# A change to a kernel

A Trainium2 kernel in Tile. Each change is traced through the code before it is run; then its result is given, and at the end why.

## The inputs

From the reference program:

~~~python
D_MODEL = 1024
BATCH = 1
SEQ = 512
DEPTH = 1
DEC_BATCH = 8
DEC_SEQ = 8
PAST_LEN = 4096
PAGE_SIZE = 128
N_HEADS_A = 8
HEAD_DK = 128
HEAD_DV = 128
D_QK = N_HEADS_A * HEAD_DK
D_VA = N_HEADS_A * HEAD_DV
D_CONV = 2 * D_QK + D_VA
CONV_W = 4
DELTA_CHUNK = 64
MLP_CHUNK = 128
N_GROUPS_B = 8
D_B = 1024
GROUP_DIM_B = D_B // N_GROUPS_B
D_FF = ((8 * D_MODEL // 3 + 255) // 256) * 256
SPLIT_POINTS = (D_CONV,
                D_CONV + D_VA,
                D_CONV + D_VA + N_HEADS_A,
                D_CONV + D_VA + 2 * N_HEADS_A,
                D_CONV + D_VA + 2 * N_HEADS_A + 2 * D_B)
D_IN = D_CONV + D_VA + 2 * N_HEADS_A + 2 * D_B + 2 * D_MODEL
kernel_name = "hybrid_gdn_chunkmlp_decoder_step"
_drawn_inputs = setup_inputs
def setup_inputs(seed: int = 0) -> dict:
    key = jax.random.key(seed)
    ks = jax.random.split(key, 24)
    f32 = jnp.float32
    def nrm(k, shape, scale):
        return jax.random.normal(k, shape, f32) * scale
    def gain(k, shape):
        return 1.0 + 0.05 * jax.random.normal(k, shape, f32)
    dt = jax.random.uniform(ks[8], (DEPTH, N_HEADS_A), f32, 0.001, 0.1)
    return {
        "x_prompt": nrm(ks[0], (BATCH, SEQ, D_MODEL), 1.0),
        "x_sample": nrm(ks[1], (DEC_BATCH, DEC_SEQ, D_MODEL), 1.0),
        "state_delta": nrm(ks[2], (DEPTH, DEC_BATCH, N_HEADS_A, HEAD_DK, HEAD_DV), 0.1),
        "state_conv": nrm(ks[3], (DEPTH, DEC_BATCH, CONV_W - 1, D_CONV), 1.0),
        "norm_pre_mix": gain(ks[4], (DEPTH, D_MODEL)),
        "w_in": nrm(ks[5], (DEPTH, D_MODEL, D_IN), D_MODEL ** -0.5),
        "conv_w": nrm(ks[6], (DEPTH, CONV_W, D_CONV), CONV_W ** -0.5),
        "a_log": jnp.log(jax.random.uniform(ks[7], (DEPTH, N_HEADS_A), f32, 1.0, 16.0)),
        "dt_bias": jnp.log(jnp.expm1(dt)),
        "delta_norm_w": gain(ks[9], (DEPTH, HEAD_DV)),
        "sgu_ln_w": gain(ks[10], (DEPTH, D_B)),
        "sgu_ln_b": nrm(ks[11], (DEPTH, D_B), 0.02),
        "w_spatial": nrm(ks[12], (DEPTH, N_GROUPS_B, MLP_CHUNK, MLP_CHUNK), MLP_CHUNK ** -0.5),
        "b_spatial": 1.0 + 0.1 * jax.random.normal(ks[13], (DEPTH, N_GROUPS_B, MLP_CHUNK), f32),
        "w_proj_a": nrm(ks[14], (DEPTH, D_VA, D_MODEL), D_VA ** -0.5),
        "w_proj_b": nrm(ks[15], (DEPTH, D_B, D_MODEL), D_B ** -0.5),
        "w_out": nrm(ks[16], (DEPTH, D_MODEL, D_MODEL), D_MODEL ** -0.5),
        "norm_post_mix": gain(ks[17], (DEPTH, D_MODEL)),
        "norm_pre_ffn": gain(ks[18], (DEPTH, D_MODEL)),
        "w_ffn_in": nrm(ks[19], (DEPTH, D_MODEL, 2 * D_FF), D_MODEL ** -0.5),
        "w_ffn_out": nrm(ks[20], (DEPTH, D_FF, D_MODEL), D_FF ** -0.5),
        "norm_post_ffn": gain(ks[21], (DEPTH, D_MODEL)),
    }
def setup_inputs(seed=0):
    import zlib
    import numpy as np
    out = dict(_drawn_inputs(seed))
    spreads = {}
    factors = {'sgu_ln_b': 2.835}
    for name, (base, spread) in spreads.items():
        noise = np.random.default_rng([zlib.crc32(name.encode()), seed]).standard_normal(out[name].shape)
        drawn = base * np.exp(spread * noise) if base else spread * noise
        out[name] = __import__('jax').numpy.asarray(drawn.astype(out[name].dtype))
    for name, factor in factors.items():
        out[name] = (out[name] * factor).astype(out[name].dtype)
    return out
~~~

## The kernel

This version passes the check below. Parts that the changes do not touch are left out, as marked.

~~~python
from contextlib import ExitStack
import concourse.bass as bass
import concourse.tile as tile
from concourse import mybir
F32 = mybir.dt.float32
F32R = mybir.dt.float32r
BF16 = mybir.dt.bfloat16
AF = mybir.ActivationFunctionType
ALU = mybir.AluOpType
P = 128
D = 1024
KT = 8
NS = 64
NP = 512
T = NS + NP
HALF = T // 2
H = 8
DFF = 2816
FT = DFF // P
NB = 32
EPS = 1e-6
C_Q, C_K, C_V, C_Z, C_AB, C_U, C_VM, C_GA, C_GB = 0, 1024, 2048, 3072, 4096, 4112, 5136, 6160, 7184
CONSTS = ["ident", "ones", "triu", "mneg", "triu_s", "ones_s", "mneg_s", "tril_s", "seqm", "seqm4"]
# ... lines 24 to 51 left out
HOST_CONSTS, CONST_OFF = _host_consts()
def tcol(t):
    return (0, NS) if t == 0 else (NS + P * (t - 1), P)
def build(tc, I, O):
    with ExitStack() as ctx:
        _build(ctx, tc, I, O)
def _build(ctx, tc, I, O):
    nc = tc.nc
    V, S, G, TE = nc.vector, nc.scalar, nc.gpsimd, nc.tensor
    ld = nc.sync.dma_start
    st = nc.gpsimd.dma_start
    x_p, x_s = I["x_prompt"][0], I["x_sample"].rearrange("s t d -> (s t) d")
    w_in = I["w_in"][0]
    def pool(name, bufs, **kw):
        return tc.tile_pool(name=name, bufs=bufs, **kw)
# ... lines 67 to 73 left out
    def mmt():
        return mm.tile([P, 512], F32, name="mmps", tag="mmps")
    def bank():
        return pg.tile([P, 512], F32, name="bank", tag="bank")
    def ev(w=T):
        return evp.tile([P, 603], F32, name="ev", tag="ev")[:, :w]
    def tt(out, a, b, op):
        V.tensor_tensor(out=out, in0=a, in1=b, op=op)
    def stt(out, a, s, b, op0, op1):
        V.scalar_tensor_tensor(out=out, in0=a, scalar=s, in1=b, op0=op0, op1=op1)
    def ts(out, a, s1, op0, s2=None, op1=None):
        if op1 is None:
            V.tensor_scalar(out=out, in0=a, scalar1=s1, scalar2=None, op0=op0)
        else:
            V.tensor_scalar(out=out, in0=a, scalar1=s1, scalar2=s2, op0=op0, op1=op1)
    def act(out, a, f, scale=1.0, accum=None):
        S.activation(out=out, in_=a, func=f, scale=scale, accum_out=accum)
    def rsqrt(out, a, eps, tmp, root=None):
        ts(a, a, eps, ALU.add)
        act(out, a, AF.Sqrt)
        V.reciprocal(out=out, in_=out)
        tt(tmp, out, out, ALU.mult)
        tt(tmp, tmp, a, ALU.mult)
        ts(tmp, tmp, -0.5, ALU.mult, 1.5, ALU.add)
        tt(out, out, tmp, ALU.mult)
        if root is not None:
            tt(root, out, a, ALU.mult)
    con = cst.tile([P, HOST_CONSTS.shape[1]], F32, name="con")
    def c(n):
        o, (r, w) = CONST_OFF[n]
        return con[:r, o:o + w]
    ident = c("ident")
# ... lines 106 to 108 left out
    for t in range(5):
        _, n = tcol(t)
        xt0[t] = p0.tile([P, D], F32, name=f"xt{t}", tag="xt")
        ld(out=xt0[t][:n], in_=x_s if t == 0 else x_p[(t - 1) * P:t * P])
        if t == 0:
            ld(out=con, in_=I["consts"])
    NROW = 121
    feat = p0.tile([P, P], F32, name="feat", bufs=1)
# ... lines 117 to 120 left out
    ps = bank()
    TE.transpose(ps[:, 0:113], feat[0:113], ident[0:113, 0:113])
    fcol = cst.tile([P, 113], F32, name="fcol")
    V.tensor_copy(fcol, ps[:, 0:113])
    def convc(tap, tile_i):
        return fcol[:, tap * 24 + tile_i:tap * 24 + tile_i + 1]
    def npm(k):
        return fcol[:, 96 + k:97 + k]
    def npf(k):
        return fcol[:, 104 + k:105 + k]
    dnw = fcol[:, 112:113]
    dtb = cst.tile([P, 2, H], F32, name="dtb")
    st(out=dtb[:, 0], in_=I["dt_bias"][0].partition_broadcast(P))
    st(out=dtb[:, 1], in_=I["a_log"][0].partition_broadcast(P))
    def norm_tile(src, n, junk, sm):
        src = src if isinstance(src, list) else [src]
        w = D // len(src)
        ss = sm.tile([P, 5], F32, name="ss", tag="ss")
        for q, a in enumerate(src):
            act(junk[:n, q * w:(q + 1) * w], a[:n], AF.Square, scale=1.0 / 32.0, accum=ss[:n, 3 * q:3 * q + 1])
        if len(src) == 2:
            tt(ss[:n, 0:1], ss[:n, 0:1], ss[:n, 3:4], ALU.add)
        rsqrt(ss[:n, 1:2], ss[:n, 0:1], EPS, ss[:n, 2:3])
        return ss[:, 1:2]
    def split_fm(src, t, hi, lo, wcol):
        o, n = tcol(t)
        for q in range(2):
            ps = bank()
            for j in range(4):
                k = 4 * q + j
                TE.transpose(ps[:, j * P:j * P + n], src[:n, k * P:(k + 1) * P], ident[:n, :n])
            for j in range(4):
                k = 4 * q + j
                act(hi[k][:, o:o + n], ps[:, j * P:j * P + n], AF.Copy, scale=wcol(k))
                stt(lo[k][:, o:o + n], ps[:, j * P:j * P + n], wcol(k), hi[k][:, o:o + n], ALU.mult, ALU.subtract)
    def fm_tiles(p, nm, tag, n=KT):
        hi = [p.tile([P, T], F32R, name=f"{nm}h{k}", tag=tag) for k in range(n)]
        lo = [p.tile([P, T], F32R, name=f"{nm}l{k}", tag=tag) for k in range(n)]
        return hi, lo
    xh, xl = fm_tiles(xk, "x", "xk")
    for t in range(5):
        _, n = tcol(t)
        junk = p0.tile([P, D], F32, name="junk", tag="junk", bufs=1)
        r = norm_tile(xt0[t], n, junk, p0)
        xs = p0.tile([P, D], F32, name="xs", tag="xs", bufs=2)
# ... lines 166 to 168 left out
    def wsplit(raw, hi, lo):
        S.copy(out=hi, in_=raw)
        tt(lo, raw, hi, ALU.subtract)
    def wunit(w, col, k0, nk):
        raw = wp.tile([P, KT, P], F32, name="wraw", tag="wraw", bufs=2)
        ld(out=raw[:, :nk], in_=w[k0 * P:(k0 + nk) * P, col:col + P].rearrange("(k p) m -> p k m", p=P))
        hi = wp.tile([P, KT, P], F32R, name="whi", tag="whi")
        lo = wp.tile([P, KT, P], F32R, name="wlo", tag="wlo")
        wsplit(raw[:, :nk], hi[:, :nk], lo[:, :nk])
        return hi, lo
    def fm(w, col, hi, lo, evac, nk=KT):
        def part(ps, hf, wh, wl, k0, n):
            for j in range(n):
                k = k0 + j
                for i, (a, b) in enumerate(((wh, hi), (wh, lo), (wl, hi))):
                    TE.matmul(ps[:, :HALF], lhsT=a[:, j, :], rhs=b[k][:, hf * HALF:(hf + 1) * HALF],
                              start=(k == 0 and i == 0), stop=(k == nk - 1 and i == 2))
        pss = [mmt(), mmt()]
        for k0 in range(0, nk, KT):
            n = min(KT, nk - k0)
            wh, wl = wunit(w, col, k0, n)
            for hf in range(2):
                part(pss[hf], hf, wh, wl, k0, n)
                if k0 + n == nk:
                    evac(hf, pss[hf], slice(hf * HALF, (hf + 1) * HALF))
    def split(src, hi, lo):
        S.copy(out=hi, in_=src)
        tt(lo, src, hi, ALU.subtract)
    gbd = dr.tile([KT, P, T], F32, name="gbd")
    gad = dr.tile([KT, P, T], F32, name="gad")
    pgd = dr.tile([KT, P, T], F32, name="pgd")
    def gate(col, dst, m):
        sg = ev()
        fm(w_in, col + m * P, xh, xl, lambda hf, ps, sl: act(sg[:, sl], ps[:, :HALF], AF.Sigmoid))
        st(out=dst[m], in_=sg)
    NGB = 4
    for m in range(NGB):
# ... lines 206 to 208 left out
    vtm = gv.tile([P, 5, D], F32, name="vtm")
    wst = gv.tile([P, 8, P], F32, name="wst")
    wbt = gv.tile([NS, 8, NS], F32, name="wbt")
    bsp = gv.tile([P, 8, P], F32, name="bsp")
    st(out=bsp.rearrange("p g i -> p (g i)"),
       in_=I["b_spatial"].rearrange("l g i -> l (g i)")[0].partition_broadcast(P))
    ab = cst.tile([P, 5, 16], F32, name="ab")
    NV = 1040
    CH = ((0, 346), (346, 694), (694, 1040))
    pw = ExitStack()
    wv = pw.enter_context(pool("wv", 1))
    lnw = wv.tile([P, 2, D], F32, name="lnw")
# ... lines 221 to 223 left out
    for k in range(KT):
        raw = wv.tile([P, NV], F32, name="vraw", tag="vraw", bufs=2)
        ld(out=raw[:, 0:D], in_=w_in[k * P:(k + 1) * P, C_VM:C_VM + D])
        ld(out=raw[:, D:NV], in_=w_in[k * P:(k + 1) * P, C_AB:C_AB + 16])
        hi = wv.tile([P, NV], F32R, name=f"vh{k}")
        lo = wv.tile([P, NV], F32R, name=f"vl{k}")
# ... lines 230 to 232 left out
    for t in range(5):
# ... lines 234 to 246 left out
        bs = wv.tile([P, 2, 6], F32, name="bs", tag="bs", bufs=2)
        mv = wv.tile([P, 4], F32, name="mv", tag="mv", bufs=2)
        for q in range(2):
            V.bn_stats(out=bs[:n, q], in_=vt[:, q * 512:(q + 1) * 512])
        V.bn_aggr(out=mv[:n, 0:2], in_=bs[:n])
# ... lines 252 to 259 left out
    wsn = wv.tile([P, 8, P], F32, name="wsn")
    st(out=wsn, in_=I["w_spatial"][0].rearrange("g i j -> i g j"))
    wbn = wv.tile([NS, 8, 8], F32, name="wbn")
    for s in range(8):
        st(out=wbn[s * 8:(s + 1) * 8], in_=I["w_spatial"][0, :, 0:8, 0:8].rearrange("g i j -> i g j"))
    wbe = wv.tile([NS, 8, NS], F32, name="wbe")
# ... lines 266 to 269 left out
        ps = bank()
# ... lines 271 to 274 left out
    ps = bank()
# ... lines 276 to 281 left out
    def okt(nm, dt=F32):
        return ok.tile([P, T], dt, name=nm, tag="ok")
    gat = cst.tile([P, 12, 5, H], F32, name="gat")
    X, E1, Z, Z2, GL, BETA, GC, EGN, EKD, SSK, SSQ, SSO = (gat[:, i] for i in range(12))
    a_, b_ = ab[:, :, 0:H], ab[:, :, H:16]
    def bc5(x):
        return x.unsqueeze(1).broadcast_to([P, 5, H])
    tt(X, a_, bc5(dtb[:, 0]), ALU.add)
    stt(E1, X, -1.0, X, ALU.mult, ALU.max)
    act(E1, E1, AF.Exp, scale=-1.0)
    ts(Z, E1, 2.0, ALU.add)
    V.reciprocal(out=Z, in_=Z)
# ... lines 294 to 304 left out
    act(BETA, b_, AF.Exp, scale=-1.0)
    ts(BETA, BETA, 1.0, ALU.add)
    V.reciprocal(out=BETA, in_=BETA)
    G.memset(gat[:, 6:12], 1.0)
    gm_s = cst.tile([NS, 8, H], F32, name="gm_s")
    tt(gm_s, GL[:NS, 0].unsqueeze(1).broadcast_to([NS, 8, H]), c("seqm").unsqueeze(2).broadcast_to([NS, 8, H]),
       ALU.mult)
    ps = bank()
# ... lines 313 to 324 left out
    EGL = cst.tile([P, 4, H], F32, name="egl")
    EGS = cst.tile([P, 8, H], F32, name="egs")
# ... lines 327 to 332 left out
    ps = bank()
# ... lines 334 to 336 left out
    gcd = dr.tile([H, T], F32, name="gcd")
# ... lines 338 to 340 left out
    obh, obl = [], []
    for g in range(8):
        ug = ev()
        fm(w_in, C_U + g * P, xh, xl, lambda hf, ps, sl: act(ug[:, sl], ps[:, :HALF], AF.Gelu))
        pm = bank()
        for cc in range(4):
            TE.matmul(pm[:, cc * P:(cc + 1) * P], lhsT=vtm[:, 1 + cc, g * P:(g + 1) * P], rhs=wst[:, g],
                      start=True, stop=True)
        pss = bank()
        TE.matmul(pss[:, :NS], lhsT=vtm[:NS, 0, g * P:(g + 1) * P], rhs=wbt[:, g], start=True, stop=True)
# ... lines 351 to 361 left out
    for m in range(KT):
        sg = ev()
        if m < NGB:
            ld(out=sg, in_=gbd[m])
        def evac(hf, ps, sl):
            if m < NGB:
                tt(sg[:, sl], ps[:, :HALF], sg[:, sl], ALU.mult)
            else:
                S.copy(out=sg[:, sl], in_=ps[:, :HALF])
        fm(I["w_proj_b"][0], m * P, obh, obl, evac)
        st(out=pgd[m], in_=sg)
    gd = ExitStack()
    dp = gd.enter_context(pool("dp", 1))
    HG = 4
    def dt_(shape, nm, bufs=1, dt=F32):
        return dp.tile(shape, dt, name=nm, tag=nm, bufs=bufs)
# ... lines 378 to 381 left out
        ps = bank()
# ... lines 383 to 385 left out
    NM = 4 * HG
    XT = dt_([P, NM, P], "XT")
    XS = dt_([NS, HG, NS], "XS")
    XH = dt_([P, NM, NS], "XH")
    ZT = dt_([P, 8 * 136], "ZT")
    PRE = [dt_([P, 611], f"pre{i}") for i in range(2)]
    for z in [XT, XS, XH, ZT] + [p_[:, 0:3] for p_ in PRE]:
        G.memset(z, 0.0)
    oF = [None] * H
    def v4(a):
        return a.rearrange("p (a b) -> p a b", b=P)
    def ck(cc):
        return slice(NS + cc * P, NS + (cc + 1) * P)
    def jk():
        return dt_([P, P], "jk", 2, BF16)
    def qkv(h0, F, part, hh):
        ti = part * 8 + h0 + hh
        pre = PRE[ti % 2]
        sv = pre[:, 515:603].rearrange("p (s e) -> p s e", e=11)
        V.tensor_copy(sv[:, :, 0:3], sct[:, ti].rearrange("p (s e) -> p s e", e=3))
        psc = []
        def evac(hf, ps, sl):
            if hf == 0:
                S.copy(out=sv[:, :, 3:11], in_=ps[:, :NS].rearrange("p (s e) -> p s e", e=8))
                S.copy(out=pre[:, 3:227], in_=ps[:, NS:HALF])
            else:
                S.copy(out=pre[:, 227:515], in_=ps[:, :HALF])
                psc.append(ps[:27, 320:448])
        fm(w_in, ti * P, xh, xl, evac)
        psc = psc[0]
        lv = dt_([P, 27], "lv", 1)
        V.tensor_copy(lv.rearrange("p (q e) -> p q e", e=3),
                      pre[:, 512:611].rearrange("p (q e) -> p q e", e=11)[:, :, 0:3])
        TE.transpose(psc, lv, ident)
        acc = ev(603)
        act(acc[:, 0:600], pre[:, 0:600], AF.Copy, scale=convc(0, ti))
        for tap in range(1, 4):
            stt(acc[:, 0:600], pre[:, tap:tap + 600], convc(tap, ti), acc[:, 0:600], ALU.mult, ALU.add)
        f = okt(f"f{part}_{h0 + hh}")
        act(f[:, NS:], acc[:, 0:512], AF.Silu)
        act(f[:, :NS].rearrange("p (s e) -> p s e", e=8),
            acc[:, 515:603].rearrange("p (s e) -> p s e", e=11)[:, :, 0:8], AF.Silu)
        F[part, hh] = f
        csn = dt_([27, P], "csn", 1)
        V.tensor_copy(csn, psc)
        f0 = part * D + (h0 + hh) * P
        st(out=O["sc_p"][0, 0][:, f0:f0 + P], in_=csn[0:3])
        st(out=O["sc_s"][0].rearrange("s r f -> (s r) f")[:, f0:f0 + P], in_=csn[3:27])
    class Delta:
        pass
    def delta(h0):
        F = {}
        hs = range(HG)
        sel = lambda a: a[:, :, h0:h0 + HG]
        Kd, Vp, an = {}, {}, {}
        L = Delta()
        def key_tiles():
            return [lambda hh=hh: qkv(h0, F, 1, hh) for hh in hs]
        def alloc():
            L.Kds = dt_([NS, HG, P], "Kds")
            L.sm = sm = dt_([P, 13, 5, HG], "sm", 1)
            L.smf = sm.rearrange("p a t h -> p a (t h)")
            L.IRK, L.FQ = sm[:, 6], sm[:, 7]
            L.CC, L.SCL, L.TMP, L.TM2 = (sm[:, i] for i in (8, 9, 10, 11))
            L.at = dt_([P, NM, P], "at")
            L.ats = dt_([NS, HG, NS], "rq")
            L.vo = dt_([P, HG, P], "vo")
            L.Vps, L.oS = L.vo[:NS], L.vo[NS:P]
            L.ans = dt_([NS, HG, NS], "ans")
        def decay(hh):
            h = h0 + hh
            gcr = ev()
            st(out=gcr, in_=gcd[h].partition_broadcast(P))
            de = ev()
            stt(de[:NS, :NS], gcr[:NS, :NS], GC[:NS, 0, h:h + 1], c("mneg_s"), ALU.subtract, ALU.min)
            for cc in range(4):
                stt(de[:, ck(cc)], gcr[:, ck(cc)], GC[:, 1 + cc, h:h + 1], c("mneg"), ALU.subtract, ALU.min)
            act(de[:NS, :NS], de[:NS, :NS], AF.Exp)
            act(de[:, NS:], de[:, NS:], AF.Exp)
            return gcr, de
        def prep_k(hh):
            h = h0 + hh
            ps = bank()
            TE.transpose(ps[:NS, 0:P], F[1, hh][:, :NS], ident)
            act(jk()[:NS], ps[:NS, 0:P], AF.Square, accum=SSK[:NS, 0, h:h + 1])
            ts(L.Kds[:, hh], ps[:NS, 0:P], EKD[:NS, 0, h:h + 1], ALU.mult)
            tp = bank()
            for cc in range(4):
                TE.transpose(tp[:, cc * P:(cc + 1) * P], F[1, hh][:, ck(cc)], ident)
            for cc in range(4):
                act(jk(), tp[:, cc * P:(cc + 1) * P], AF.Square, accum=SSK[:, 1 + cc, h:h + 1])
            Kd[hh] = dt_([P, 4, P], "Kd", HG)
            tt(Kd[hh], v4(tp), EKD[:, 1:5, h:h + 1].broadcast_to([P, 4, P]), ALU.mult)
        def norm_k():
            V.tensor_copy(L.sm[:, 0], sel(SSK))
            rsqrt(L.smf[:, 2], L.smf[:, 0], EPS, L.smf[:, 4], L.smf[:, 6])
            tt(L.CC, L.sm[:, 2], L.sm[:, 2], ALU.mult)
            tt(L.CC, L.CC, sel(BETA), ALU.mult)
        def gram(hh):
            _, de = decay(hh)
            pgs = bank()
            TE.matmul(pgs[:NS, 0:NS], lhsT=F[1, hh][:, :NS], rhs=F[1, hh][:, :NS], start=True, stop=True)
            stt(L.ats[:, hh], pgs[:NS, 0:NS], L.CC[:NS, 0, hh:hh + 1], de[:NS, :NS], ALU.mult, ALU.mult)
            pk = bank()
            for cc in range(4):
                TE.matmul(pk[:, cc * P:(cc + 1) * P], lhsT=F[1, hh][:, ck(cc)], rhs=F[1, hh][:, ck(cc)],
                          start=True, stop=True)
            for cc in range(4):
                stt(L.at[:, hh * 4 + cc], pk[:, cc * P:(cc + 1) * P], L.CC[:, 1 + cc, hh:hh + 1], de[:, ck(cc)],
                    ALU.mult, ALU.mult)
        def invert():
            at, ats = L.at, L.ats
            NE = NM * 4 + 2 * HG
            d1 = dr.tile([NE, NB, NB], F32, name=f"d1_{h0}")
            d2 = dr.tile([2, NE, NB, NB], F32, name=f"d2_{h0}")
# ... lines 501 to 562 left out
            for q in range(0, NM, 8):
                pp = bank().rearrange("p (m c) -> p m c", c=NS)
                for m in range(8):
                    TE.matmul(pp[0:64, m], lhsT=p2[64:P, q + m], rhs=XT[64:P, q + m, 64:P], start=True, stop=True)
                ts(XT[0:64, q:q + 8, 64:P], pp[0:64], -1.0, ALU.mult)
            yield
        def val(hh):
            qkv(h0, F, 2, hh)
            ps = bank()
            TE.transpose(ps[:NS, 0:P], F[2, hh][:, :NS], ident)
            ts(L.Vps[:, hh], ps[:NS, 0:P], L.IRK[:NS, 0, hh:hh + 1], ALU.mult)
            tv = bank()
            for cc in range(4):
                TE.transpose(tv[:, cc * P:(cc + 1) * P], F[2, hh][:, ck(cc)], ident)
            Vp[hh] = dt_([P, 4, P], "Vp", HG)
            tt(Vp[hh], v4(tv), L.IRK[:, 1:5, hh:hh + 1].broadcast_to([P, 4, P]), ALU.mult)
        def query(hh):
            h = h0 + hh
            qkv(h0, F, 0, hh)
            gcr, de = decay(hh)
            sq = bank()
            TE.matmul(sq[NS:P, 0:P], lhsT=F[0, hh][:, :NS], rhs=ident, start=True, stop=True)
            TE.matmul(sq[:NS, P:P + NS], lhsT=F[1, hh][:, :NS], rhs=F[0, hh][:, :NS], start=True, stop=True)
            act(jk()[NS:P], sq[NS:P, 0:P], AF.Square, accum=SSQ[NS:P, 0, h:h + 1])
            tt(L.ans[:, hh], sq[:NS, P:P + NS], de[:NS, :NS], ALU.mult)
            tq = bank()
            for cc in range(4):
                TE.transpose(tq[:, cc * P:(cc + 1) * P], F[0, hh][:, ck(cc)], ident)
            for cc in range(4):
                act(jk(), tq[:, cc * P:(cc + 1) * P], AF.Square, accum=SSQ[:, 1 + cc, h:h + 1])
            pq = bank()
            for cc in range(4):
                TE.matmul(pq[:, cc * P:(cc + 1) * P], lhsT=F[1, hh][:, ck(cc)], rhs=F[0, hh][:, ck(cc)],
                          start=True, stop=True)
            an[hh] = dt_([P, NP], "an", HG)
            tt(an[hh], pq, de[:, NS:], ALU.mult)
            act(gcr, gcr, AF.Exp)
            tt(F[0, hh], F[0, hh], gcr, ALU.mult)
        def norm_q():
            V.tensor_copy(L.sm[:, 1], sel(SSQ))
            rsqrt(L.smf[:, 3], L.smf[:, 1], EPS, L.smf[:, 5])
            ts(L.FQ, L.sm[:, 3], P ** -0.5, ALU.mult)
        zv = ZT.rearrange("p (s c) -> p s c", c=136)
        def sample(q):
            pr = (2 * q, 2 * q + 1)
            Vps, oS, CC = L.Vps, L.oS, L.CC
            Si = {}
            px = bank()
            for i, hh in enumerate(pr):
                Si[i] = dt_([P, 8, P], "Si", 2)
                ld(out=Si[i], in_=I["state_delta"][0, :, h0 + hh].rearrange("s k v -> k s v"))
                for o_, f in ((0, F[1, hh]), (NS, F[0, hh])):
                    V.tensor_copy(zv[:, :, o_:o_ + 8], f[:, :NS].rearrange("p (s e) -> p s e", e=8))
                for s in range(8):
                    TE.matmul(px[:, i * P:(i + 1) * P], lhsT=ZT[:, s * P:(s + 1) * P], rhs=Si[i][:, s],
                              start=(s == 0), stop=(s == 7))
            yield
            rq = dt_([P, 2, P], "rq", 1)
            for i, hh in enumerate(pr):
                stt(rq[:NS, i], px[:NS, i * P:(i + 1) * P], EGN[:NS, 0, h0 + hh:h0 + hh + 1], Vps[:, hh],
                    ALU.mult, ALU.add)
            S.copy(out=rq[NS:P], in_=px[NS:P, 0:256].rearrange("p (a b) -> p a b", b=P))
            for i, hh in enumerate(pr):
                TE.matmul(px[:NS, 256 + i * P:256 + (i + 1) * P], lhsT=XS[:, hh], rhs=rq[:NS, i], start=True, stop=True)
            w2 = dt_([NS, 2, P], "w2s", 1)
            tt(w2, px[:NS, 256:512].rearrange("p (a b) -> p a b", b=P),
               CC[:NS, 0, pr[0]:pr[0] + 2].unsqueeze(2).broadcast_to([NS, 2, P]), ALU.mult)
            for i, hh in enumerate(pr):
                TE.matmul(px[NS:P, i * P:(i + 1) * P], lhsT=L.ans[:, hh], rhs=w2[:, i], start=True, stop=True)
            yield
            tt(oS[:, pr[0]:pr[0] + 2], px[NS:P, 0:256].rearrange("p (a b) -> p a b", b=P), rq[NS:P], ALU.add)
            for i, hh in enumerate(pr):
                h = h0 + hh
                act(jk()[NS:P], oS[:, hh], AF.Square, accum=SSO[NS:P, 0, h:h + 1])
                we = dt_([NS, 4, P], "xe")
                tt(we, w2[:, i].unsqueeze(1).broadcast_to([NS, 4, P]), c("seqm4").unsqueeze(2).broadcast_to([NS, 4, P]),
                   ALU.mult)
                for z in range(2):
                    ps = bank()
                    rows = slice(32 * z, 32 * z + 32)
                    TE.matmul(ps, lhsT=L.Kds[rows, hh], rhs=we[rows].rearrange("p s v -> p (s v)"), start=True, stop=True)
                    for s in range(4):
                        sq = 4 * z + s
                        stt(Si[i][:, sq], Si[i][:, sq], EGS[:, sq, h:h + 1], ps[:, s * P:(s + 1) * P], ALU.mult, ALU.add)
                st(out=O["sd_s"][0, :, h].rearrange("s k v -> k s v"), in_=Si[i])
                yield
        def scan():
            CC = L.CC
            L.oR = oR = dt_([P, HG, 4, P], "at")
            St = {q: dt_([P, 2, P], "St", 2) for q in range(2)}
            for cc in range(4):
                for q in range(2):
                    pr = (2 * q, 2 * q + 1)
                    S0 = St[q]
                    pA = bank()
                    Rw = {}
                    if cc == 0:
                        for i, hh in enumerate(pr):
                            Rw[i] = Vp[hh][:, 0]
                    else:
                        for i, hh in enumerate(pr):
                            TE.matmul(pA[:, i * P:(i + 1) * P], lhsT=F[1, hh][:, ck(cc)], rhs=S0[:, i],
                                      start=True, stop=True)
                        R = dt_([P, 2, P], "R", 2)
                        for i, hh in enumerate(pr):
                            stt(R[:, i], pA[:, i * P:(i + 1) * P], EGN[:, 1 + cc, h0 + hh:h0 + hh + 1], Vp[hh][:, cc],
                                ALU.mult, ALU.add)
                            Rw[i] = R[:, i]
                    for i, hh in enumerate(pr):
                        TE.matmul(pA[:, 256 + i * P:256 + (i + 1) * P], lhsT=XT[:, hh * 4 + cc], rhs=Rw[i],
                                  start=True, stop=True)
                    w2 = dt_([P, 2, P], "w2", 2)
                    for i, hh in enumerate(pr):
                        act(w2[:, i], pA[:, 256 + i * P:256 + (i + 1) * P], AF.Copy, scale=CC[:, 1 + cc, hh:hh + 1])
                    pB = bank()
                    for i, hh in enumerate(pr):
                        TE.matmul(pB[:, i * P:(i + 1) * P], lhsT=Kd[hh][:, cc], rhs=w2[:, i], start=True, stop=True)
                    pO = pA
                    for i, hh in enumerate(pr):
                        o_ = pO[:, i * P:(i + 1) * P]
                        if cc:
                            TE.matmul(o_, lhsT=F[0, hh][:, ck(cc)], rhs=S0[:, i], start=True, stop=False)
                        TE.matmul(o_, lhsT=an[hh][:, cc * P:(cc + 1) * P], rhs=w2[:, i], start=(cc == 0), stop=True)
                    if cc == 0:
                        V.tensor_copy(S0.rearrange("p a b -> p (a b)"), pB[:, 0:256])
                    else:
                        for i, hh in enumerate(pr):
                            stt(S0[:, i], S0[:, i], EGL[:, cc, h0 + hh:h0 + hh + 1], pB[:, i * P:(i + 1) * P],
                                ALU.mult, ALU.add)
                    for i, hh in enumerate(pr):
                        act(jk(), pO[:, i * P:(i + 1) * P], AF.Square, accum=SSO[:, 1 + cc, h0 + hh:h0 + hh + 1])
                        S.copy(out=oR[:, hh, cc], in_=pO[:, i * P:(i + 1) * P])
                    yield
                if cc % 2 == 0:
                    yield from sample(cc // 2)
            for q in range(2):
                st(out=O["sd_p"][0, 0, h0 + 2 * q:h0 + 2 * q + 2].rearrange("h k v -> k h v"), in_=St[q])
        def output():
            oR, oS, TMP, SCL, FQ = L.oR, L.oS, L.TMP, L.SCL, L.FQ
            tt(TMP, FQ, FQ, ALU.mult)
            tt(TMP, TMP, sel(SSO), ALU.mult)
            ts(TMP, TMP, 1.0 / P, ALU.mult)
            rsqrt(SCL, TMP, EPS, L.TM2)
            tt(SCL, SCL, FQ, ALU.mult)
            tt(oS, oS, SCL[NS:P, 0].unsqueeze(2).broadcast_to([NS, HG, P]), ALU.mult)
            for hh in hs:
                oF[h0 + hh] = okt(f"oF{h0 + hh}")
            ps = bank()
            for hh in hs:
                TE.transpose(ps[:, hh * NS:(hh + 1) * NS], oS[:, hh], ident[NS:P, NS:P])
            for hh in hs:
                act(oF[h0 + hh][:, :NS], ps[:, hh * NS:(hh + 1) * NS], AF.Copy, scale=dnw)
            for hh in hs:
                tt(oR[:, hh], oR[:, hh], SCL[:, 1:5, hh:hh + 1].broadcast_to([P, 4, P]), ALU.mult)
                ps = bank()
                for cc in range(4):
                    TE.transpose(ps[:, cc * P:(cc + 1) * P], oR[:, hh, cc], ident)
                act(oF[h0 + hh][:, NS:], ps, AF.Copy, scale=dnw)
# ... lines 721 to 725 left out
    def ztile(h):
        sg = ev()
        def evac(hf, ps, sl):
            act(sg[:, sl], ps[:, :HALF], AF.Silu)
            tt(sg[:, sl], sg[:, sl], oF[h][:, sl], ALU.mult)
        fm(w_in, C_Z + h * P, xh, xl, evac)
        oah[h], oal[h] = okt(f"oah{h}", F32R), okt(f"oal{h}", F32R)
        split(sg, oah[h], oal[h])
    def gate_b_late(m):
        pbt = ev()
        ld(out=pbt, in_=pgd[m])
        sg = ev()
        def evac(hf, ps, sl):
            act(sg[:, sl], ps[:, :HALF], AF.Sigmoid)
            tt(sg[:, sl], sg[:, sl], pbt[:, sl], ALU.mult)
        fm(w_in, C_GB + m * P, xh, xl, evac)
        st(out=pgd[m], in_=sg)
    def weave(gen, tiles, steps):
        n, done = len(tiles), 0
        for i, _ in enumerate(gen):
            while done < n and done * steps < (i + 1) * n:
                tiles[done]()
                done += 1
        for t_ in tiles[done:]:
            t_()
    dA, dB = delta(0), delta(4)
    ga = [lambda m=m: gate(C_GA, gad, m) for m in range(KT)]
    gb = [lambda m=m: gate_b_late(m) for m in range(NGB, KT)]
    zt = [lambda h=h: ztile(h) for h in range(H)]
    def keys(d):
        d.alloc()
        for hh in range(HG):
            d.prep_k(hh)
        d.norm_k()
        for hh in range(HG):
            d.gram(hh)
    def fill(d):
        return [lambda hh=hh: d.val(hh) for hh in range(HG)] + [lambda hh=hh: d.query(hh) for hh in range(HG)]
    def chain(*gens):
        for g in gens:
            yield from g
    def stage(f):
        f()
        yield
    for t_ in dA.key_tiles():
        t_()
    keys(dA)
    weave(dA.invert(), fill(dA) + [dA.norm_q] + gb[:4], 12)
    weave(chain(dA.scan(), stage(dA.output), stage(lambda: keys(dB))), ga[:1] + dB.key_tiles() + ga[1:4], 18)
    weave(dB.invert(), fill(dB) + [dB.norm_q] + ga[4:], 12)
    weave(chain(dB.scan(), stage(dB.output)), zt[:4], 17)
    for t_ in zt[4:]:
        t_()
    gd.close()
    mh, ml = fm_tiles(xk, "m", "xk")
    for m in range(KT):
        ga, pb_ = ev(), ev()
        ld(out=ga, in_=gad[m])
        ld(out=pb_, in_=pgd[m])
        def evac(hf, ps, sl):
            tt(ga[:, sl], ps[:, :HALF], ga[:, sl], ALU.mult)
            tt(ga[:, sl], ga[:, sl], pb_[:, sl], ALU.add)
            split(ga[:, sl], mh[m][:, sl], ml[m][:, sl])
        fm(I["w_proj_a"][0], m * P, oah, oal, evac)
    x1p = ctx.enter_context(pool("x1p", 1, side="right"))
    x1 = x1p.tile([P, 5, D], F32, name="x1")
    wo = ExitStack()
    wop = wo.enter_context(pool("wop", 1, side="right"))
    npx = wop.tile([P, D], F32, name="npx")
    st(out=npx, in_=I["norm_post_mix"][0].partition_broadcast(P))
    woh, wol = [], []
    for k in range(KT):
        raw = wp.tile([P, KT, P], F32, name="wraw", tag="wraw", bufs=2).rearrange("p k m -> p (k m)")
        ld(out=raw, in_=I["w_out"][0, k * P:(k + 1) * P])
        if k < KT - 1:
            hi = wop.tile([P, D], F32R, name=f"oh{k}")
            lo = wop.tile([P, D], F32R, name=f"ol{k}")
        else:
            hi = wp.tile([P, KT, P], F32R, name="whi", tag="whi").rearrange("p k m -> p (k m)")
            lo = wp.tile([P, KT, P], F32R, name="wlo", tag="wlo").rearrange("p k m -> p (k m)")
        wsplit(raw, hi, lo)
        woh.append(hi)
        wol.append(lo)
    hh_, hl_ = fm_tiles(ok, "h", "ok")
    for t in range(5):
        o, n = tcol(t)
        xt = wop.tile([P, D], F32, name="xr", tag="xr", bufs=2)
        ld(out=xt[:n], in_=x_s if t == 0 else x_p[(t - 1) * P:t * P])
        ps = (mmt(), bank())
        for k in range(KT):
            for i, (a, b) in enumerate(((mh, woh), (mh, wol), (ml, woh))):
                for q in range(2):
                    TE.matmul(ps[q], lhsT=a[k][:, o:o + P], rhs=b[k][:, q * 512:(q + 1) * 512],
                              start=(k == 0 and i == 0), stop=(k == KT - 1 and i == 2))
        r = norm_tile([p_[:, :] for p_ in ps], n, x1[:, t], wop)
        for q in range(2):
            qs = slice(q * 512, (q + 1) * 512)
            stt(x1[:n, t, qs], ps[q][:n], r[:n], npx[:n, qs], ALU.mult, ALU.mult)
        tt(x1[:n, t], x1[:n, t], xt[:n], ALU.add)
        r = norm_tile(x1[:, t], n, xt, wop)
        ts(xt[:n], x1[:n, t], r[:n], ALU.mult)
        split_fm(xt, t, hh_, hl_, npf)
    wo.close()
    fp = ctx.enter_context(pool("fp", 2, side="right"))
    ah = [(xk if k < 16 else fp).tile([P, T], F32R, name=f"ah{k}", tag="xk" if k < 16 else f"ah{k}",
                                      bufs=16 if k < 16 else 1) for k in range(FT)]
    al = [fp.tile([P, T], F32R, name=f"al{k}", tag=f"al{k}", bufs=1) for k in range(FT)]
    wfi = I["w_ffn_in"][0]
    for m in range(FT):
        sg = ev()
        fm(wfi, m * P, hh_, hl_, lambda hf, ps, sl: act(sg[:, sl], ps[:, :HALF], AF.Silu))
        def evac(hf, ps, sl):
            tt(sg[:, sl], ps[:, :HALF], sg[:, sl], ALU.mult)
            split(sg[:, sl], ah[m][:, sl], al[m][:, sl])
        fm(wfi, DFF + m * P, hh_, hl_, evac)
    okc.close()
    gt = ctx.enter_context(pool("gt", 2))
    ytm = gt.tile([P, 5, D], F32, name="ytm", bufs=1)
    nfx = gt.tile([P, D], F32, name="nfx", bufs=1)
    st(out=nfx, in_=I["norm_post_ffn"][0].partition_broadcast(P))
    ssy = gt.tile([P, 5, 8], F32, name="ssy", bufs=1)
    G.memset(ssy, 1.0)
    for m in range(KT):
        yf = ev()
        fm(I["w_ffn_out"][0], m * P, ah, al, lambda hf, ps, sl: act(yf[:, sl], ps[:, :HALF], AF.Copy), nk=FT)
        pt = bank()
        for cc in range(4):
            TE.transpose(pt[:, cc * P:(cc + 1) * P], yf[:, NS + cc * P:NS + (cc + 1) * P], ident)
        for cc in range(4):
            act(ev()[:, :P], pt[:, cc * P:(cc + 1) * P], AF.Square, scale=1.0 / 32.0,
# ... lines 856 to 863 left out
    ry = gt.tile([P, 5], F32, name="ry", bufs=1)
    rs_ = gt.tile([P, 2, 5], F32, name="rs_", bufs=1)
    V.tensor_reduce(out=rs_[:, 0], in_=ssy, axis=mybir.AxisListType.X, op=ALU.add)
    rsqrt(ry, rs_[:, 0], EPS, rs_[:, 1])
    for t in range(5):
        _, n = tcol(t)
        stt(x1[:n, t], ytm[:n, t], ry[:n, t:t + 1], x1[:n, t], ALU.mult, ALU.add)
        out = O["y_s"].rearrange("s t d -> (s t) d") if t == 0 else O["y_p"][0, (t - 1) * P:t * P]
        ld(out=out, in_=x1[:n, t])
_INS = ["x_prompt", "x_sample", "state_delta", "state_conv", "norm_pre_mix", "w_in", "conv_w", "a_log", "dt_bias",
        "delta_norm_w", "sgu_ln_w", "sgu_ln_b", "w_spatial", "b_spatial", "w_proj_a", "w_proj_b", "w_out",
        "norm_post_mix", "norm_pre_ffn", "w_ffn_in", "w_ffn_out", "norm_post_ffn"]
_OUTS = {"y_p": (1, 512, 1024), "y_s": (8, 8, 1024), "sd_p": (1, 1, 8, 128, 128), "sc_p": (1, 1, 3, 3072),
         "cv_p": (1, 1, 128, 1024), "sd_s": (1, 8, 8, 128, 128), "sc_s": (1, 8, 3, 3072), "cv_s": (1, 8, 8, 1024)}
def kernel(**inputs):
# ... lines 879 to 882 left out
    arrays, I, O = {}, {}, {}
# ... lines 884 to 886 left out
    for name, a in arrays.items():
        I[name] = nc.dram_tensor(name, a.shape, mybir.dt.from_np(a.dtype), kind="ExternalInput").ap()
    for name, shape in _OUTS.items():
        O[name] = nc.dram_tensor("out_" + name, shape, F32, kind="ExternalOutput").ap()
# ... lines 891 to 894 left out
TCKW = {"schedule_with_timeline_sim": True}
~~~

## The check

Each version is built for the chip and then run in the instruction-level simulator with its race detector on. The run must end, and the outputs must be finite and agree with the reference within bounds. A version can fail by a data race, a semaphore race, a deadlock, NaN or inf, wrong values, a read of memory that it has not written, or a refusal by the build. The simulator fills memory that was never written with NaN and refuses most reads of bytes that still belong to an earlier tile. Tile gives a tile its slot at its first write; tiles of one tag take their slots in the order in which the code first writes them, while other ready work may be reordered; a deadlock over slots is found when the kernel is built.

## Change 1, to the kernel above

~~~diff
--- before.py
+++ after.py
@@ -13,7 +13,8 @@
 NS = 64
 NP = 512
 T = NS + NP
-HALF = T // 2
+SPL = NS + 2 * P
+HF = (slice(0, SPL), slice(SPL, T))
 H = 8
 DFF = 2816
 FT = DFF // P
@@ -181,16 +182,18 @@
             for j in range(n):
                 k = k0 + j
                 for i, (a, b) in enumerate(((wh, hi), (wh, lo), (wl, hi))):
-                    TE.matmul(ps[:, :HALF], lhsT=a[:, j, :], rhs=b[k][:, hf * HALF:(hf + 1) * HALF],
+                    TE.matmul(ps, lhsT=a[:, j, :], rhs=b[k][:, HF[hf]],
                               start=(k == 0 and i == 0), stop=(k == nk - 1 and i == 2))
-        pss = [mmt(), mmt()]
+        full = [mmt(), mmt()]
+        pss = [full[0][:, :SPL], full[1][:, :T - SPL]]
         for k0 in range(0, nk, KT):
             n = min(KT, nk - k0)
             wh, wl = wunit(w, col, k0, n)
             for hf in range(2):
                 part(pss[hf], hf, wh, wl, k0, n)
                 if k0 + n == nk:
-                    evac(hf, pss[hf], slice(hf * HALF, (hf + 1) * HALF))
+                    evac(hf, pss[hf], HF[hf])
+        return full
     def split(src, hi, lo):
         S.copy(out=hi, in_=src)
         tt(lo, src, hi, ALU.subtract)
@@ -199,7 +202,7 @@
     pgd = dr.tile([KT, P, T], F32, name="pgd")
     def gate(col, dst, m):
         sg = ev()
-        fm(w_in, col + m * P, xh, xl, lambda hf, ps, sl: act(sg[:, sl], ps[:, :HALF], AF.Sigmoid))
+        fm(w_in, col + m * P, xh, xl, lambda hf, ps, sl: act(sg[:, sl], ps, AF.Sigmoid))
         st(out=dst[m], in_=sg)
     NGB = 4
     for m in range(NGB):
@@ -341,7 +344,7 @@
     obh, obl = [], []
     for g in range(8):
         ug = ev()
-        fm(w_in, C_U + g * P, xh, xl, lambda hf, ps, sl: act(ug[:, sl], ps[:, :HALF], AF.Gelu))
+        fm(w_in, C_U + g * P, xh, xl, lambda hf, ps, sl: act(ug[:, sl], ps, AF.Gelu))
         pm = bank()
         for cc in range(4):
             TE.matmul(pm[:, cc * P:(cc + 1) * P], lhsT=vtm[:, 1 + cc, g * P:(g + 1) * P], rhs=wst[:, g],
@@ -365,9 +368,9 @@
             ld(out=sg, in_=gbd[m])
         def evac(hf, ps, sl):
             if m < NGB:
-                tt(sg[:, sl], ps[:, :HALF], sg[:, sl], ALU.mult)
+                tt(sg[:, sl], ps, sg[:, sl], ALU.mult)
             else:
-                S.copy(out=sg[:, sl], in_=ps[:, :HALF])
+                S.copy(out=sg[:, sl], in_=ps)
         fm(I["w_proj_b"][0], m * P, obh, obl, evac)
         st(out=pgd[m], in_=sg)
     gd = ExitStack()
@@ -403,16 +406,13 @@
         pre = PRE[ti % 2]
         sv = pre[:, 515:603].rearrange("p (s e) -> p s e", e=11)
         V.tensor_copy(sv[:, :, 0:3], sct[:, ti].rearrange("p (s e) -> p s e", e=3))
-        psc = []
         def evac(hf, ps, sl):
             if hf == 0:
                 S.copy(out=sv[:, :, 3:11], in_=ps[:, :NS].rearrange("p (s e) -> p s e", e=8))
-                S.copy(out=pre[:, 3:227], in_=ps[:, NS:HALF])
+                S.copy(out=pre[:, 3:SPL - NS + 3], in_=ps[:, NS:])
             else:
-                S.copy(out=pre[:, 227:515], in_=ps[:, :HALF])
-                psc.append(ps[:27, 320:448])
-        fm(w_in, ti * P, xh, xl, evac)
-        psc = psc[0]
+                S.copy(out=pre[:, SPL - NS + 3:515], in_=ps)
+        psc = fm(w_in, ti * P, xh, xl, evac)[1][:27, 384:512]
         lv = dt_([P, 27], "lv", 1)
         V.tensor_copy(lv.rearrange("p (q e) -> p q e", e=3),
                       pre[:, 512:611].rearrange("p (q e) -> p q e", e=11)[:, :, 0:3])
@@ -440,7 +440,7 @@
         Kd, Vp, an = {}, {}, {}
         L = Delta()
         def key_tiles():
-            return [lambda hh=hh: qkv(h0, F, 1, hh) for hh in hs]
+            return [lambda hh=hh: qkv(h0, F, 1, hh) for hh in hs] + [lambda hh=hh: qkv(h0, F, 0, hh) for hh in hs]
         def alloc():
             L.Kds = dt_([NS, HG, P], "Kds")
             L.sm = sm = dt_([P, 13, 5, HG], "sm", 1)
@@ -476,13 +476,25 @@
                 act(jk(), tp[:, cc * P:(cc + 1) * P], AF.Square, accum=SSK[:, 1 + cc, h:h + 1])
             Kd[hh] = dt_([P, 4, P], "Kd", HG)
             tt(Kd[hh], v4(tp), EKD[:, 1:5, h:h + 1].broadcast_to([P, 4, P]), ALU.mult)
-        def norm_k():
+        def prep_q(hh):
+            h = h0 + hh
+            sq = bank()
+            TE.matmul(sq[NS:P, 0:P], lhsT=F[0, hh][:, :NS], rhs=ident, start=True, stop=True)
+            act(jk()[NS:P], sq[NS:P, 0:P], AF.Square, accum=SSQ[NS:P, 0, h:h + 1])
+            tq = bank()
+            for cc in range(4):
+                TE.transpose(tq[:, cc * P:(cc + 1) * P], F[0, hh][:, ck(cc)], ident)
+            for cc in range(4):
+                act(jk(), tq[:, cc * P:(cc + 1) * P], AF.Square, accum=SSQ[:, 1 + cc, h:h + 1])
+        def norm_qk():
             V.tensor_copy(L.sm[:, 0], sel(SSK))
-            rsqrt(L.smf[:, 2], L.smf[:, 0], EPS, L.smf[:, 4], L.smf[:, 6])
+            V.tensor_copy(L.sm[:, 1], sel(SSQ))
+            rsqrt(L.smf[:, 2:4], L.smf[:, 0:2], EPS, L.smf[:, 4:6], L.smf[:, 6:8])
             tt(L.CC, L.sm[:, 2], L.sm[:, 2], ALU.mult)
             tt(L.CC, L.CC, sel(BETA), ALU.mult)
+            ts(L.FQ, L.sm[:, 3], P ** -0.5, ALU.mult)
         def gram(hh):
-            _, de = decay(hh)
+            gcr, de = decay(hh)
             pgs = bank()
             TE.matmul(pgs[:NS, 0:NS], lhsT=F[1, hh][:, :NS], rhs=F[1, hh][:, :NS], start=True, stop=True)
             stt(L.ats[:, hh], pgs[:NS, 0:NS], L.CC[:NS, 0, hh:hh + 1], de[:NS, :NS], ALU.mult, ALU.mult)
@@ -493,6 +505,16 @@
             for cc in range(4):
                 stt(L.at[:, hh * 4 + cc], pk[:, cc * P:(cc + 1) * P], L.CC[:, 1 + cc, hh:hh + 1], de[:, ck(cc)],
                     ALU.mult, ALU.mult)
+            TE.matmul(pgs[:NS, P:P + NS], lhsT=F[1, hh][:, :NS], rhs=F[0, hh][:, :NS], start=True, stop=True)
+            tt(L.ans[:, hh], pgs[:NS, P:P + NS], de[:NS, :NS], ALU.mult)
+            pq = bank()
+            for cc in range(4):
+                TE.matmul(pq[:, cc * P:(cc + 1) * P], lhsT=F[1, hh][:, ck(cc)], rhs=F[0, hh][:, ck(cc)],
+                          start=True, stop=True)
+            an[hh] = dt_([P, NP], "an", HG)
+            tt(an[hh], pq, de[:, NS:], ALU.mult)
+            act(gcr, gcr, AF.Exp)
+            tt(F[0, hh], F[0, hh], gcr, ALU.mult)
         def invert():
             at, ats = L.at, L.ats
             NE = NM * 4 + 2 * HG
@@ -566,8 +588,9 @@
                     TE.matmul(pp[0:64, m], lhsT=p2[64:P, q + m], rhs=XT[64:P, q + m, 64:P], start=True, stop=True)
                 ts(XT[0:64, q:q + 8, 64:P], pp[0:64], -1.0, ALU.mult)
             yield
+        def val_tiles():
+            return [lambda hh=hh: qkv(h0, F, 2, hh) for hh in hs]
         def val(hh):
-            qkv(h0, F, 2, hh)
             ps = bank()
             TE.transpose(ps[:NS, 0:P], F[2, hh][:, :NS], ident)
             ts(L.Vps[:, hh], ps[:NS, 0:P], L.IRK[:NS, 0, hh:hh + 1], ALU.mult)
@@ -576,32 +599,6 @@
                 TE.transpose(tv[:, cc * P:(cc + 1) * P], F[2, hh][:, ck(cc)], ident)
             Vp[hh] = dt_([P, 4, P], "Vp", HG)
             tt(Vp[hh], v4(tv), L.IRK[:, 1:5, hh:hh + 1].broadcast_to([P, 4, P]), ALU.mult)
-        def query(hh):
-            h = h0 + hh
-            qkv(h0, F, 0, hh)
-            gcr, de = decay(hh)
-            sq = bank()
-            TE.matmul(sq[NS:P, 0:P], lhsT=F[0, hh][:, :NS], rhs=ident, start=True, stop=True)
-            TE.matmul(sq[:NS, P:P + NS], lhsT=F[1, hh][:, :NS], rhs=F[0, hh][:, :NS], start=True, stop=True)
-            act(jk()[NS:P], sq[NS:P, 0:P], AF.Square, accum=SSQ[NS:P, 0, h:h + 1])
-            tt(L.ans[:, hh], sq[:NS, P:P + NS], de[:NS, :NS], ALU.mult)
-            tq = bank()
-            for cc in range(4):
-                TE.transpose(tq[:, cc * P:(cc + 1) * P], F[0, hh][:, ck(cc)], ident)
-            for cc in range(4):
-                act(jk(), tq[:, cc * P:(cc + 1) * P], AF.Square, accum=SSQ[:, 1 + cc, h:h + 1])
-            pq = bank()
-            for cc in range(4):
-                TE.matmul(pq[:, cc * P:(cc + 1) * P], lhsT=F[1, hh][:, ck(cc)], rhs=F[0, hh][:, ck(cc)],
-                          start=True, stop=True)
-            an[hh] = dt_([P, NP], "an", HG)
-            tt(an[hh], pq, de[:, NS:], ALU.mult)
-            act(gcr, gcr, AF.Exp)
-            tt(F[0, hh], F[0, hh], gcr, ALU.mult)
-        def norm_q():
-            V.tensor_copy(L.sm[:, 1], sel(SSQ))
-            rsqrt(L.smf[:, 3], L.smf[:, 1], EPS, L.smf[:, 5])
-            ts(L.FQ, L.sm[:, 3], P ** -0.5, ALU.mult)
         zv = ZT.rearrange("p (s c) -> p s c", c=136)
         def sample(q):
             pr = (2 * q, 2 * q + 1)
@@ -693,8 +690,6 @@
                         act(jk(), pO[:, i * P:(i + 1) * P], AF.Square, accum=SSO[:, 1 + cc, h0 + hh:h0 + hh + 1])
                         S.copy(out=oR[:, hh, cc], in_=pO[:, i * P:(i + 1) * P])
                     yield
-                if cc % 2 == 0:
-                    yield from sample(cc // 2)
             for q in range(2):
                 st(out=O["sd_p"][0, 0, h0 + 2 * q:h0 + 2 * q + 2].rearrange("h k v -> k h v"), in_=St[q])
         def output():
@@ -706,7 +701,7 @@
             tt(SCL, SCL, FQ, ALU.mult)
             tt(oS, oS, SCL[NS:P, 0].unsqueeze(2).broadcast_to([NS, HG, P]), ALU.mult)
             for hh in hs:
-                oF[h0 + hh] = okt(f"oF{h0 + hh}")
+                oF[h0 + hh] = F[0, hh]
             ps = bank()
             for hh in hs:
                 TE.transpose(ps[:, hh * NS:(hh + 1) * NS], oS[:, hh], ident[NS:P, NS:P])
@@ -726,7 +721,7 @@
     def ztile(h):
         sg = ev()
         def evac(hf, ps, sl):
-            act(sg[:, sl], ps[:, :HALF], AF.Silu)
+            act(sg[:, sl], ps, AF.Silu)
             tt(sg[:, sl], sg[:, sl], oF[h][:, sl], ALU.mult)
         fm(w_in, C_Z + h * P, xh, xl, evac)
         oah[h], oal[h] = okt(f"oah{h}", F32R), okt(f"oal{h}", F32R)
@@ -736,7 +731,7 @@
         ld(out=pbt, in_=pgd[m])
         sg = ev()
         def evac(hf, ps, sl):
-            act(sg[:, sl], ps[:, :HALF], AF.Sigmoid)
+            act(sg[:, sl], ps, AF.Sigmoid)
             tt(sg[:, sl], sg[:, sl], pbt[:, sl], ALU.mult)
         fm(w_in, C_GB + m * P, xh, xl, evac)
         st(out=pgd[m], in_=sg)
@@ -756,11 +751,24 @@
         d.alloc()
         for hh in range(HG):
             d.prep_k(hh)
-        d.norm_k()
+            d.prep_q(hh)
+            yield
+        d.norm_qk()
+        yield
         for hh in range(HG):
             d.gram(hh)
-    def fill(d):
-        return [lambda hh=hh: d.val(hh) for hh in range(HG)] + [lambda hh=hh: d.query(hh) for hh in range(HG)]
+            yield
+    def both(d):
+        a, b = d.scan(), chain(d.sample(0), d.sample(1))
+        for _ in range(10):
+            next(a, None)
+            yield
+            next(b, None)
+            yield
+    def vals(d):
+        for hh in range(HG):
+            d.val(hh)
+            yield
     def chain(*gens):
         for g in gens:
             yield from g
@@ -769,11 +777,10 @@
         yield
     for t_ in dA.key_tiles():
         t_()
-    keys(dA)
-    weave(dA.invert(), fill(dA) + [dA.norm_q] + gb[:4], 12)
-    weave(chain(dA.scan(), stage(dA.output), stage(lambda: keys(dB))), ga[:1] + dB.key_tiles() + ga[1:4], 18)
-    weave(dB.invert(), fill(dB) + [dB.norm_q] + ga[4:], 12)
-    weave(chain(dB.scan(), stage(dB.output)), zt[:4], 17)
+    weave(chain(keys(dA), dA.invert(), vals(dA)), dA.val_tiles() + gb + ga[:2], 18)
+    weave(chain(both(dA), stage(dA.output), keys(dB)), dB.key_tiles() + ga[2:4], 30)
+    weave(chain(dB.invert(), vals(dB)), dB.val_tiles() + ga[4:], 13)
+    weave(chain(both(dB), stage(dB.output)), zt[:4], 22)
     for t_ in zt[4:]:
         t_()
     gd.close()
@@ -783,7 +790,7 @@
         ld(out=ga, in_=gad[m])
         ld(out=pb_, in_=pgd[m])
         def evac(hf, ps, sl):
-            tt(ga[:, sl], ps[:, :HALF], ga[:, sl], ALU.mult)
+            tt(ga[:, sl], ps, ga[:, sl], ALU.mult)
             tt(ga[:, sl], ga[:, sl], pb_[:, sl], ALU.add)
             split(ga[:, sl], mh[m][:, sl], ml[m][:, sl])
         fm(I["w_proj_a"][0], m * P, oah, oal, evac)
@@ -807,17 +814,20 @@
         woh.append(hi)
         wol.append(lo)
     hh_, hl_ = fm_tiles(ok, "h", "ok")
-    for t in range(5):
+    def wo_mm(t):
         o, n = tcol(t)
-        xt = wop.tile([P, D], F32, name="xr", tag="xr", bufs=2)
-        ld(out=xt[:n], in_=x_s if t == 0 else x_p[(t - 1) * P:t * P])
         ps = (mmt(), bank())
         for k in range(KT):
             for i, (a, b) in enumerate(((mh, woh), (mh, wol), (ml, woh))):
                 for q in range(2):
                     TE.matmul(ps[q], lhsT=a[k][:, o:o + P], rhs=b[k][:, q * 512:(q + 1) * 512],
                               start=(k == 0 and i == 0), stop=(k == KT - 1 and i == 2))
-        r = norm_tile([p_[:, :] for p_ in ps], n, x1[:, t], wop)
+        return ps
+    def wo_norm(t, ps):
+        o, n = tcol(t)
+        xt = wop.tile([P, D], F32, name="xr", tag="xr", bufs=2)
+        ld(out=xt[:n], in_=x_s if t == 0 else x_p[(t - 1) * P:t * P])
+        r = norm_tile(list(ps), n, x1[:, t], wop)
         for q in range(2):
             qs = slice(q * 512, (q + 1) * 512)
             stt(x1[:n, t, qs], ps[q][:n], r[:n], npx[:n, qs], ALU.mult, ALU.mult)
@@ -825,6 +835,11 @@
         r = norm_tile(x1[:, t], n, xt, wop)
         ts(xt[:n], x1[:n, t], r[:n], ALU.mult)
         split_fm(xt, t, hh_, hl_, npf)
+    prev = wo_mm(0)
+    for t in range(5):
+        cur = wo_mm(t + 1) if t < 4 else None
+        wo_norm(t, prev)
+        prev = cur
     wo.close()
     fp = ctx.enter_context(pool("fp", 2, side="right"))
     ah = [(xk if k < 16 else fp).tile([P, T], F32R, name=f"ah{k}", tag="xk" if k < 16 else f"ah{k}",
@@ -833,9 +848,9 @@
     wfi = I["w_ffn_in"][0]
     for m in range(FT):
         sg = ev()
-        fm(wfi, m * P, hh_, hl_, lambda hf, ps, sl: act(sg[:, sl], ps[:, :HALF], AF.Silu))
+        fm(wfi, m * P, hh_, hl_, lambda hf, ps, sl: act(sg[:, sl], ps, AF.Silu))
         def evac(hf, ps, sl):
-            tt(sg[:, sl], ps[:, :HALF], sg[:, sl], ALU.mult)
+            tt(sg[:, sl], ps, sg[:, sl], ALU.mult)
             split(sg[:, sl], ah[m][:, sl], al[m][:, sl])
         fm(wfi, DFF + m * P, hh_, hl_, evac)
     okc.close()
@@ -847,7 +862,7 @@
     G.memset(ssy, 1.0)
     for m in range(KT):
         yf = ev()
-        fm(I["w_ffn_out"][0], m * P, ah, al, lambda hf, ps, sl: act(yf[:, sl], ps[:, :HALF], AF.Copy), nk=FT)
+        fm(I["w_ffn_out"][0], m * P, ah, al, lambda hf, ps, sl: act(yf[:, sl], ps, AF.Copy), nk=FT)
         pt = bank()
         for cc in range(4):
             TE.transpose(pt[:, cc * P:(cc + 1) * P], yf[:, NS + cc * P:NS + (cc + 1) * P], ident)
~~~

### Trace

1. Hunks in order.
   - `HALF` becomes `SPL = 320`, with `HF = (0:320, 320:576)`.
   - `fm` slices two `mmt()` tiles to 320 and 256 columns and returns `full`.
   - All evacuations use `ps` whole.
   - `qkv` fills `pre` with a new split and puts `psc` at `full[1][:27, 384:512]`.
   - `key_tiles` also projects the queries.
   - `prep_q` and `norm_qk` are new, and `gram` takes over the `an`, `ans` and `exp(gcr)` work of `query`.
   - `val_tiles` is split from `val`.
   - `scan` no longer runs `sample`; `both` alternates them.
   - `output` reuses `F[0, hh]` (tag "ok") as `oF`.
   - The weaves are recounted.
   - The `w_out` loop is pipelined by one tile (tags "mmps" and "bank").

2. Column split. T = 576, so the slices hold 320 and 576-320 = 256 columns. The outputs `full[0][:, :320]` and `full[1][:, :256]` match the rhs widths, and 320 fp32 is 1280 B, inside a 2 KiB bank. The printed users of `HALF` are `fm` (in `part` and in its `evac` call), `gate`, the Gelu, `w_proj_b`, `qkv`, `ztile`, `gate_b_late`, `w_proj_a`, and the FFN in and out. Each has a hunk, so no name is left dangling there.

3. `pre` coverage. Half 0 writes `pre[:, 3:259]` from `ps[:, 64:320]`, 256 columns each. Half 1 writes `pre[:, 259:515]` from 256 columns. Columns 0:3 come from the memset, and 515:603 from `sv`: three state columns by `tensor_copy`, eight by `S.copy`. Tap 3 reads 3:603. `lv` takes 512+11q to 514+11q, the last being 602. Is anything unwritten read? No; columns 603:611 lie only in the padded view.

4. `psc`. Columns 384:512 lie beyond the 256 written ones, and the transpose writes [27, 128] before `csn` reads it. The accumulation group of that bank is already stopped, and half 1 was copied out by `S.copy(out=pre[:, SPL - NS + 3:515], in_=ps)`, which `lv` depends on. The Trainium skill's PSUM page says `first_mm` clears bits and not data, and nothing accumulates there afterwards, so the bits do not matter.

5. Query work inside `gram`. `prep_q` reads raw `F[0, hh]`. Could it see the version scaled by exp(gc)? The scaling is the last line of `gram`, and `keys` runs all four `prep_q` before any `gram`. In `gram` both query products, `pgs[:NS, P:P + NS]` and `pq`, precede the scaling. The second `pgs` matmul has `start=True` in a bank whose first result was already read by the `stt` into `L.ats`; a WAR dependency orders them, and the clear loses nothing because data stays. Each Vector operation of the query work has at most one PSUM input (`pgs` or `pq`, with `de` in SBUF).

6. `norm_qk`. `smf[:, 0:2]` is written by the two `tensor_copy` calls, from `SSK` and `SSQ`. Their unwritten halves of t = 0 hold 1.0 from `G.memset(gat[:, 6:12], 1.0)`. The result goes to planes 2:4, the temporary to 4:6 and the roots to 6:8. Plane 6 is `IRK`, sqrt of SSK as before. Plane 7 takes the query root and is then overwritten by `ts(L.FQ, ...)`. Planes 8 to 11 are untouched. The values are the old ones.

7. First weave: 10 tiles, steps 18. The test `done * 18 < (i + 1) * 10` runs value tiles 0 to 3 at i+1 = 1, 2, 4, 6. `keys` alone yields 4+1+4 = 9 times, so `F[2, hh]` exists long before `vals`. `alloc` runs on the generator's first step, ahead of every `L.` use.

8. Second weave: tile k runs after step 3k+1. Key tiles fall at 1, 4, 7, 10 and queries at 13, 16, 19, 22. `both` yields 20 times and `output` once, so `prep_q(0)` of dB is step 22 and `prep_q(3)` step 25. `F[0, 0]` comes at 13 and `F[0, 3]` at 22. Is each ready? Query hh is produced at 13+3hh and needed at 22+hh; for hh = 3 that is 22 against 25.

9. Third weave: tiles at i+1 = 1, 2, 4, 5, while `val(hh)` is at Y+1+hh, Y being the yields of `invert`. Two yields suffice. `invert` is partly left out; one yield is printed, at its end, and the old pacing was 12 steps. The count is not settled in print, but nothing points below two.

10. `both`. `scan` yields 8 times and the ninth `next` issues the `sd_p` stores. Each `sample` yields 2+2 = 4, so 8 in all, and the ninth call ends it. Ten rounds exhaust both. `output` then sees every `oS`, `oR` and `SSO` write. The two generators share only `jk` (2 buffers, no use kept) and read-only F, CC and EGN. `rq`, `w2s` and `Si` belong to `sample`; `R`, `w2` and `St` to `scan`.

11. PSUM slots. `px` now lives across a `scan` step, which holds `pA` and `pB`: three "bank" tiles. In `gram`, `pgs` overlaps `pk`, and `pgs` is finished before `pq` is written: two. Before, the printed peak was two. The pool depth is left out (lines 67 to 73). Eight banks serve `mm` (at least two) and `pg`, so a depth of three or more fits, though it is not proven.

12. "ok" slots. `fm_tiles(ok, "h", "ok")` keeps 16 live, so at least 16 exist. dA holds K4+Q4+V4 = 12. During `both(dA)` the V tiles are dead: K4+Q4 plus seven of dB's 8 makes at most 15. At dB's values: dA Q4 (as `oF`), dB K4, Q4 and V4 make 16, dA's K tiles having had their last read in `scan` and `sample`. In `both(dB)`, 12 are live. Each `ztile` reads its `oF` before `split` writes two, so the counts are 13, 14, 15, 16. Later tiles start from 8+4 = 12, since K is dead, and again end at 13 to 16. Every release comes earlier in code order, so no wait closes on itself.

13. `oF[h0 + hh] = F[0, hh]`. Does `output` overwrite a tile still to be read? `scan` and `sample` have issued all their reads. The `act` calls write columns 0:64 and 64:576, the whole tile, before `ztile` multiplies. The dtype is F32, as `okt` gave before.

14. Single-slot "dp" tags between dA and dB. `Kds`, `sm`, `at` and `ans` of dB are first written in `keys(dB)`, after `output` of dA. `vo` is written in `vals(dB)`. `ats` shares "rq" with the sample's `rq`, whose last read is in `sample(1)`. `an` has four slots and its dA readers are in `scan`. `at` of dB follows the `oR` transposes. Each is ordered.

15. `w_out` pipeline. `prev` and `cur` hold two "mmps" and two "bank" tiles. `split_fm` takes its bank after the `stt` lines have read `prev`, so two stay live. `fm` with nk = 22 already needs two "mmps" slots. `list(ps)` satisfies the `isinstance` test. `xt` rotates over two buffers and its load sits before its reads. `mh`, `ml` and `woh` do not change in between.

16. Method export. Lines 721 to 725 are left out and unchanged; how `norm_qk`, `prep_q` and `val_tiles` reach `L` is not visible there.

17. Gate order: `gb` runs its four late gates in the first weave, and `ga[:2]`, `ga[2:4]`, `ga[4:]` cover m = 0 to 7 before `gad` is loaded. The later rebinding of `ga` follows every use.

18. Weighing. No fault follows from the printed lines. The riskiest new access is the in-place reuse of `F[0, hh]` as `oF`, closed by `oF[h0 + hh] = F[0, hh]` running only after `both` is exhausted. The remaining doubt is the third live bank in `both`, which would show as a slot deadlock at build, and the unseen export lines. The forecast is a pass.

Verdict before the run: it passes the check (chance of passing: 84 in 100).

### Result

The version passed the check.

## Why change 1 passed

A near version read memory that it had not written, or went out of bounds:

~~~text
RuntimeError: Attempt to read data for sbuf tensor sm_2933 (id: 265) accessed memory that's potentially conflicting with
  - vl6_613 (line 229, 
~~~

From that version to this one (the hunks that bear on the fault; 12 others are left out):

~~~diff
--- before.py
+++ after.py
@@ -589,6 +589,7 @@
                 ts(XT[0:64, q:q + 8, 64:P], pp[0:64], -1.0, ALU.mult)
             yield
+        def val_tiles():
+            return [lambda hh=hh: qkv(h0, F, 2, hh) for hh in hs]
         def val(hh):
-            qkv(h0, F, 2, hh)
             ps = bank()
             TE.transpose(ps[:NS, 0:P], F[2, hh][:, :NS], ident)
@@ -765,6 +766,8 @@
             next(b, None)
             yield
-    def fill(d):
-        return [lambda hh=hh: d.val(hh) for hh in range(HG)]
+    def vals(d):
+        for hh in range(HG):
+            d.val(hh)
+            yield
     def chain(*gens):
         for g in gens:
@@ -775,7 +778,7 @@
     for t_ in dA.key_tiles():
         t_()
-    weave(chain(keys(dA), dA.invert()), fill(dA) + gb + ga[:2], 22)
+    weave(chain(keys(dA), dA.invert(), vals(dA)), dA.val_tiles() + gb + ga[:2], 18)
     weave(chain(both(dA), stage(dA.output), keys(dB)), dB.key_tiles() + ga[2:4], 30)
-    weave(dB.invert(), fill(dB) + ga[4:], 13)
+    weave(chain(dB.invert(), vals(dB)), dB.val_tiles() + ga[4:], 13)
     weave(chain(both(dB), stage(dB.output)), zt[:4], 22)
     for t_ in zt[4:]:
~~~

The easiest thing to break was the read of `L.IRK` in `val`. `IRK` is plane 6 of `sm`, and the root output of `norm_qk`'s `rsqrt` writes it. `ts(L.Vps[:, hh], ...)` and the `Vp` multiply read it. The old kernel finished `keys(dA)` before its weave began. This change puts `keys(dA)`, now a generator, inside the weave.

The near version wove `fill(dA)` beside it, with 10 tiles and 22 steps. By `done * steps < (i + 1) * n` the four `val` calls fall after steps 1, 3, 5 and 7. `keys` runs `norm_qk` in step 5. So `val(0)` and `val(1)` were issued while no byte of that `sm` had been written. The message says the same: a read of `sm_2933` touches bytes that may still belong to `vl6_613`, a tile of the closed `wv` pool. It does not name the reading instruction; `val(0)`'s `ts` is likely.

`weave(chain(keys(dA), dA.invert(), vals(dA)), dA.val_tiles() + gb + ga[:2], 18)` prevents this. Only `qkv` and the gates, which do not touch `sm`, float beside the generator, and every `val` of dA follows `norm_qk` in one generator. For dB, `keys(dB)` ends in the preceding weave. The stated check fails a read of memory that was not written, and Tile gives a tile its slot at its first write. Tile tracks dependencies from the accesses as they are traced, so a read issued before any write has no producer to wait for.

On a chip. No chip run of this version is shown, and a pass in the simulator leaves that open.

The trace in hindsight. The forecast was right. Steps 6 and 7 come nearest to deciding it: plane 6 is identified as `IRK`, and the chain order is laid out. But step 7 tests only `F[2, hh]` and `alloc`; no step asks whether `norm_qk` precedes `val`'s read of `IRK`, the near version's fault.

Step 6 is false in "Planes 8 to 11 are untouched": the `rsqrt` leaves them alone, but `norm_qk` writes `L.CC`, which is plane 8. The old `norm_k` wrote it too, so this does no harm.

Step 10 is false in "The two generators share only `jk`": both also write `SSO` (plane 0 in `sample`, planes 1 to 4 in `scan`) and both draw tiles of tag "bank".

The pass settles step 11's doubt about a slot deadlock with `px`, `pA` and `pB` live, and step 16's doubt about the exported methods. Step 9 rested on the left-out yields of `invert`, step 11 on an unprinted pool depth.

To carry over. When a setup function becomes a generator woven with other work, list each tile it writes, such as `sm`, and count the steps to show that every woven reader is issued after that write; an allocated handle is not enough.
